# A change to a kernel

A Trainium2 kernel in Tile. Each change is traced through the code before it is run; then its result is given, and at the end why.

## The inputs

From the reference program:

~~~python
D_MODEL = 1024
BATCH = 1
SEQ = 2048
DEPTH = 1
MIX_WIDTH = D_MODEL
SB_WIDTH = D_MODEL // 2
SB_HEADS = 8
SB_HEAD_DIM = SB_WIDTH // SB_HEADS
POOL_WIDTH = MIX_WIDTH - SB_WIDTH
POOL_WINDOWS = (2, 4, 8, 16)
POOL_GROUPS = len(POOL_WINDOWS)
POOL_GROUP_DIM = POOL_WIDTH // POOL_GROUPS
IN_WIDTH = 3 * SB_WIDTH + POOL_WIDTH
D_FF = -(-8 * D_MODEL // (3 * 256)) * 256
Q_BLOCK = 128
N_MOD = 6
EPS = 1e-6
kernel_name = "hybrid_stickbreak_pool_block"
_drawn_inputs = setup_inputs
def setup_inputs(seed: int = 0) -> dict:
    key = jax.random.key(seed)
    ks = jax.random.split(key, 16)
    f32 = jnp.float32
    def nrm(k, shape, fan_in):
        return jax.random.normal(k, shape, f32) * fan_in ** -0.5
    def gain(k):
        return 1.0 + 0.05 * jax.random.normal(k, (DEPTH, D_MODEL), f32)
    return {
        "x": jax.random.normal(ks[0], (BATCH, SEQ, D_MODEL), f32),
        "c": jax.random.normal(ks[1], (BATCH, D_MODEL), f32),
        "w_cond": nrm(ks[2], (DEPTH, D_MODEL, N_MOD * D_MODEL), D_MODEL),
        "b_cond": 0.01 * jax.random.normal(ks[3], (DEPTH, N_MOD * D_MODEL), f32),
        "g_mix_pre": gain(ks[4]),
        "g_mix_post": gain(ks[5]),
        "w_in": nrm(ks[6], (DEPTH, D_MODEL, IN_WIDTH), D_MODEL),
        "w_pool": nrm(ks[7], (DEPTH, POOL_GROUPS, POOL_GROUP_DIM, POOL_GROUP_DIM), POOL_GROUP_DIM),
        "pool_scale": 1.0 + 0.1 * jax.random.normal(ks[8], (DEPTH, POOL_WIDTH), f32),
        "w_out": nrm(ks[9], (DEPTH, MIX_WIDTH, D_MODEL), MIX_WIDTH),
        "g_ffn_pre": gain(ks[10]),
        "g_ffn_post": gain(ks[11]),
        "w_gate": nrm(ks[12], (DEPTH, D_MODEL, D_FF), D_MODEL),
        "w_up": nrm(ks[13], (DEPTH, D_MODEL, D_FF), D_MODEL),
        "w_down": nrm(ks[14], (DEPTH, D_FF, D_MODEL), D_FF),
    }
def setup_inputs(seed=0):
    import zlib
    import numpy as np
    out = dict(_drawn_inputs(seed))
    spreads = {}
    factors = {'b_cond': 3.724}
    for name, (base, spread) in spreads.items():
        noise = np.random.default_rng([zlib.crc32(name.encode()), seed]).standard_normal(out[name].shape)
        drawn = base * np.exp(spread * noise) if base else spread * noise
        out[name] = __import__('jax').numpy.asarray(drawn.astype(out[name].dtype))
    for name, factor in factors.items():
        out[name] = (out[name] * factor).astype(out[name].dtype)
    return out
~~~

## The kernel

This version passes the check below. Parts that the changes do not touch are left out, as marked.

~~~python
import itertools
from contextlib import ExitStack
import concourse.bass as bass
import concourse.tile as tile
from concourse import mybir
from concourse.masks import make_identity
# ... lines 7 to 13 stand in the diff
PSUM = bass.MemoryType.PSUM
DRAM = bass.MemoryType.DRAM
P = 128
S = 2048
D = 1024
KC = D // P
HK = KC // 2
HEADS = 8
DH = 64
SBW = 512
NG = 4
DFF = 2816
NF = DFF // P
TB = 512
NTB = S // TB
# ... lines 29 to 36 stand in the diff
LOAD_AT = (-20, -8)
SPLIT_AT = ((-14, -11, -8, -5), (-8, -6, -4, -2))
@with_exitstack
def block_kernel(ctx, tc, x, c, w_cond, b_cond, g_mix_pre, g_mix_post, w_in, w_pool,
                 pool_scale, w_out, g_ffn_pre, g_ffn_post, w_gate, w_up, w_down, out):
    nc = tc.nc
    xf = x[0]
    of = out[0]
# ... lines 45 to 47 left out
    def raw(ap):
        return ap.bitcast(F32)
    def split(hi, lo, src, low=nc.vector):
        nc.scalar.copy(hi, src)
        low.tensor_tensor(lo, src, raw(hi), ALU.subtract)
    def rows(w):
        return w.rearrange("(kc p) n -> p kc n", p=P)
    def mm3(ps, terms, first=True, last=True):
        n = len(terms)
        for i, ((lh, ll), (rh, rl)) in enumerate(terms):
# ... lines 58 to 63 stand in the diff
    dram = ctx.enter_context(tc.tile_pool(name="dram", bufs=1, space=DRAM))
    const = ctx.enter_context(tc.tile_pool(name="const", bufs=1))
    def dt(name, shape):
        return dram.tile(shape, F32, tag=name, name=name)
    qd = [[dt(f"qd{i}_{tb}", [2, P, TB]) for tb in range(NTB)] for i in range(4)]
    kd = [[dt(f"kd{i}_{tb}", [2, P, TB]) for tb in range(NTB)] for i in range(4)]
    vd = [dt(f"vd{i}", [TB, HEADS, P]) for i in range(NTB)]
    mtd = [dt(f"mtd{i}", [KC, P, TB]) for i in range(NTB)]
    mld = [dt(f"mld{i}", [HK, P, TB]) for i in range(NTB)]
    x1d = [dt(f"x1d{i}", [P, D]) for i in range(NT)]
    h2d = [dt(f"h2d{i}", [P, KC, P]) for i in range(NT)]
    ga = [{n: dt(f"ga{sb}{n}", [P, NF // 2, TB]) for n in ("a11", "a12", "s1", "s2", "s3", "s4", "a22")} for sb in range(2)]
    f0d = [dt(f"f0d{i}", [P, TB]) for i in range(NT // 2)]
    lated = {n: [dt(f"late{n}{i}", [P, 4, P]) for i in range(4)] for n in ("t1", "t4")}
    td = {n: dt(f"td{n}", [P, NF // 2, TB]) for n in ("t1", "t2", "t3", "t4")}
# ... lines 79 to 81 left out
    ident = const.tile([P, P], F32, tag="ident", name="ident")
    make_identity(nc, ident)
# ... lines 84 to 87 left out
    def ft(tag, name, shape=(P, TB)):
        return fx.tile(list(shape), F32, tag=tag, bufs=FT[tag], name=name)
    def rstd_of(pool, ss, name):
        v = pool.tile([P, 1], F32, tag="rs_v", bufs=2, name=f"{name}_v")
        nc.vector.tensor_scalar(v, ss, 1.0 / D, EPS, ALU.mult, ALU.add)
# ... lines 93 to 95 left out
    def modulated_t(pool, new_ps, xs, a, b, name):
        for half in range(2):
            pt = new_ps(f"{name}_pt{half}")
            for j in range(4):
                kc = 4 * half + j
                nc.tensor.transpose(pt[:, j * P:(j + 1) * P], xs[:, kc * P:(kc + 1) * P], ident)
            h32 = ft("tr", f"{name}_h{half}", (P, 4, P)) if pool is fx else pool.tile([P, 4, P], F32, tag="h32", bufs=4, name=f"{name}_h{half}")
            for j in range(4):
                kc = 4 * half + j
                if half:
                    nc.scalar.activation(h32[:, j, :], pt[:, j * P:(j + 1) * P], AF.Identity,
                                         bias=b[:, kc:kc + 1], scale=a[:, kc:kc + 1])
                else:
                    nc.vector.tensor_scalar(h32[:, j, :], pt[:, j * P:(j + 1) * P],
                                            a[:, kc:kc + 1], b[:, kc:kc + 1], ALU.mult, ALU.add)
            yield slice(4 * half, 4 * half + 4), h32
    ph1 = ExitStack()
    order = ExitStack()
    order.enter_context(tc.manual_schedule(engines={ET.PE, ET.Activation, ET.DVE, ET.Pool}))
    psp = ctx.enter_context(tc.tile_pool(name="ps1", bufs=2, space=PSUM, reuse_waits="tile"))
    c1 = open_pool(ph1, "c1")
    wst = open_pool(ph1, "wst", bufs=2)
# ... lines 118 to 139 left out
    halo = [c1.tile([P, 16], F32, tag=f"halo{g}", name=f"halo{g}") for g in range(NG)]
    hts = ExitStack()
    wsp = open_pool(hts, "wsp", bufs=2, side="right")
    ha = open_pool(hts, "ha", side="right")
    hb = open_pool(hts, "hb", side="right")
# ... lines 145 to 177 left out
        ps = t_ps(f"cp{part}").rearrange("p (c n) -> p c n", n=64)
# ... lines 179 to 185 left out
        hi, lo = (tokp.tile([P, D], F32R, tag=tag, name=f"gs{part}{tag}") for tag in ("xt", "xs"))
# ... lines 187 to 189 left out
        for _ in range(4):
# ... lines 191 to 220 left out
        for _ in range(1 if part in (2, 5) else 4):
# ... lines 222 to 228 left out
    def rest_of_cond():
        end = iter(())
        for part in (3, 4, 2, 5):
# ... lines 232 to 237 left out
            end = cond_end(part, acc)
        for _ in end:
            yield
    def normed_rows(tb, j, xs=None, xt=None):
        t0 = tb * TB + j * P
        if xt is None:
            xt = tokp.tile([P, D], F32, tag="xt", name=f"xt{tb}_{j}")
# ... lines 245 to 249 left out
        else:
            nc.scalar.activation(xt, xs, AF.Square, accum_out=ss)
            xt = xs
# ... lines 253 to 257 left out
    def tokens(tb, k, cols=slice(0, TB)):
# ... lines 259 to 264 left out
        ht[tb] = (pool.tile([P, KC, TB], F32R, tag="hi", name=f"hth{tb}"),
                  pool.tile([P, KC, TB], F32R, tag="lo", name=f"htl{tb}"))
    def put_tokens(tb, j, xs):
        hi, lo = ht[tb]
        cols = slice(j * P, (j + 1) * P)
        for kcs, h32 in modulated_t(tokp, t_ps, xs, mods["am"], mods["bm"], f"x{tb}_{j}"):
            eng = nc.gpsimd if kcs.start == 0 else nc.vector
            def low(h=hi[:, kcs, cols], l=lo[:, kcs, cols], src=h32, eng=eng):
                nc.scalar.copy(h, src)
                eng.tensor_tensor(l, src, raw(h), ALU.subtract)
            lows.append(low)
# ... lines 276 to 288 left out
    def store_qk(tb, ps, dst, name):
        pool, tag, bufs = (tokp, "e", 2) if tb < 2 else (wst, "e", 1)
        both = pool.tile([P, 2, TB], F32R, tag=tag, bufs=bufs, name=f"{name}_{tb}")
        split(both[:, 0], both[:, 1], ps)
        nc.sync.dma_start(dst[tb].rearrange("l p t -> p l t"), raw(both))
    def pool_ops(tb, ps, g):
# ... lines 295 to 299 left out
        def take():
            if m is None:
                nc.scalar.copy(u[:, 16:], ps)
            else:
                nc.scalar.mul(u[:, 16:], ps, 1.0 / win)
                nc.scalar.copy(m, ps)
# ... lines 306 to 313 stand in the diff
            cur = up.tile([P, 16 + TB], F32, tag=f"us{n % 2}", name=f"us{g}_{tb}_{step}")
            yield lambda: (nc.gpsimd if attending else nc.vector).tensor_tensor(cur[:, ahead:], prev[:, ahead:],
                                                  prev[:, ahead - step:16 + TB - step], ALU.add)
            prev, step, ahead, n = cur, 2 * step, ahead + 2 * step, n + 1
        if m is None:
            m = up.tile([P, TB], F32, tag="um", name=f"um{g}_{tb}")
        def mean():
# ... lines 321 to 324 left out
            nc.vector.scalar_tensor_tensor(m, prev[:, 16:], 1.0 / win, u[:, 16:], ALU.mult, ALU.subtract)
            if tb == 0:
                first = up.tile([P, 16], F32, tag="uf", name=f"uf{g}")
                nc.vector.tensor_tensor(first[:, 0:win], prev[:, 16:16 + win], rcnt[:, 0:win], ALU.mult)
                nc.vector.tensor_tensor(m[:, 0:win], first[:, 0:win], u[:, 16:16 + win], ALU.subtract)
# ... lines 330 to 332 left out
    attending = False
# ... lines 334 to 344 left out
    def chunk_load(chunk, th, pair=None, w32=None):
        kind, m = chunk
        nm = f"w{kind}{m}_{th}"
        if w32 is None:
            w32 = wst.tile([P, KC, P], F32, tag="w32", name=f"{nm}_32")
        n0 = base[kind] + m * P
        nc.sync.dma_start(w32, rows(w_in)[:, :, n0:n0 + P])
        return (w32, *(pair or (wsp.tile([P, KC, P], F32R, tag="wh", name=f"{nm}_h"),
                                wsp.tile([P, KC, P], F32R, tag="wl", name=f"{nm}_l"))))
    def chunk_split(c, part):
        ks = slice(2 * part, 2 * part + 2)
        split(c[1][:, ks, :], c[2][:, ks, :], c[0][:, ks, :], nc.gpsimd)
    def pieces(th, chunks, tasks, loaded):
        loaded = dict(enumerate(loaded))
        todo = {}
        for n in {n: 0 for n, _ in tasks if n not in loaded}:
            at = KC * [n for n, _ in tasks].index(n)
            todo.setdefault(at + LOAD_AT[th], []).append((n, None))
# ... lines 363 to 367 left out
        for i, (n, tb) in enumerate(tasks):
            kind, m = chunks[n]
            ps = mm_ps(f"{kind}{m}_{tb}", attending)
            for k in range(KC):
# ... lines 372 to 375 left out
                mm3(ps, [((w[1][:, k, :], w[2][:, k, :]), tokens(tb, k))],
                    first=k == 0, last=k == KC - 1)
# ... lines 378 to 388 left out
    def take_chunk(chunk, tb, ps):
        kind, m = chunk
        if kind == "u":
            ops = pool_ops(tb, ps, m)
# ... lines 393 to 396 left out
    def v_pieces(wvs, pool):
        for tb in (1, 0, 2, 3):
            for j in range(4):
                ps = mm_ps(f"v{tb}_{j}")
                cols = slice(j * P, (j + 1) * P)
                for k in range(KC):
                    mm3(ps, [(tokens(tb, k, cols), (wvs[0][:, k, :], wvs[1][:, k, :]))],
                        first=k == 0, last=k == KC - 1)
# ... lines 405 to 417 left out
        for n, _ in enumerate(main):
# ... lines 419 to 422 left out
        for ops, _, _ in sides:
# ... lines 424 to 427 left out
    early = [hb.tile([P, 4, D], F32, tag=tag, name=f"early_{tag}") for tag in ("hi", "lo")]
# ... lines 429 to 431 left out
    turned = hc.tile([P, KC, TB], F32, tag="hi", name="turned")
    wcs = hc.tile([P, 4, 2, TB], F32, tag="lo", name="wcs")
# ... lines 434 to 442 left out
    halves = [slice(half * TB, (half + 1) * TB) for half in range(2)]
# ... lines 444 to 472 left out
        ps = t_ps(f"am_columns{half}").rearrange("p (c n) -> p c n", n=64)
# ... lines 474 to 486 left out
        hi, lo = tokens(tb, kc)
        a, b = mods["am"][:, kc:kc + 1], mods["bm"][:, kc:kc + 1]
        h32 = tokp.tile([P, TB], F32, tag="h32", bufs=4, name=f"h{tb}_{kc}")
        nc.scalar.activation(hi, src, AF.Identity, bias=b, scale=a)
# ... lines 491 to 506 left out
        if (n, tb) not in first_ps:
            first_ps[n, tb] = first_banks.get((n, tb), z_ps)(f"first{n}_{tb}")
        ps = first_ps[n, tb]
# ... lines 510 to 527 left out
    raws = hb.tile([P, 4, D], F32, tag="hi", name="raws")
    sums.append(psum("z0", 1, "am1"))
    def early_chunk(n):
        loaded.append(chunk_load(chunks[n], 0, [tokp.tile([P, KC, P], F32R, tag=("xs", "xt")[n - 2], name=f"early{n}{l}") for l in "hl"],
# ... lines 532 to 565 left out
    for scale in scales:
# ... lines 567 to 573 left out
    spare = hc.tile([P, 4, D], F32, tag="hi", name="spare")
    rest = rest_of_cond()
    for scale in scales:
# ... lines 577 to 582 left out
    ht[1] = [hb.tile([P, 2, HK, TB], F32R, tag="hi", name="ht1a"), hc.tile([P, 2, HK, TB], F32R, tag="lo", name="ht1b")]
# ... lines 584 to 615 left out
    def v_weight_ops():
        condst.close()
        pool = open_pool(pro, "wv", bufs=2, side="right")
        wvs.extend((pool, pool.tile([P, KC, SBW], F32R, tag="wvh", bufs=1, name="wvh"),
                    pool.tile([P, KC, SBW], F32R, tag="wvl", bufs=1, name="wvl")))
        for j in range(4):
            cols = slice(j * P, (j + 1) * P)
# ... lines 623 to 625 left out
            for part in range(4):
                ks = slice(2 * part, 2 * part + 2)
# ... lines 628 to 632 left out
    def pool_map_ops():
# ... lines 634 to 637 left out
        for g in range(NG):
            wp.append([pool.tile([P, P], F32R, tag=f"wp{n}{g}", bufs=1, name=f"wp{n}{g}") for n in "hl"])
            pt = t_ps(f"wpt{g}")
            nc.tensor.transpose(pt[:, 0:P], p32[:, g], ident)
            nc.vector.tensor_scalar_mul(p32[:, g], pt[:, 0:P], colv[:, 64 + g:65 + g])
            yield
            split(*wp[g], p32[:, g])
            yield
    def out_weight_ops():
        w32 = hc.tile([P, KC, TB], F32, tag="hi", name="wo32")
        parts = hc.tile([P, 2, 4, TB], F32R, tag="lo", name="wo_parts")
        jobs = [(k, half) for k in (4, 5, 6, 7, 0, 1, 2, 3) for half in range(2)]
        def load(i):
            k, half = jobs[i]
            nc.sync.dma_start(w32[:, i % KC], w_out[k * P:(k + 1) * P, half * TB:(half + 1) * TB])
        def store(i):
            k, half = jobs[i]
            for l in range(2):
                nc.sync.dma_start(wod[k][l][:, half * TB:(half + 1) * TB], raw(parts[:, l, i % 4]))
        for i in range(4):
            load(i)
        for _ in range(4):
            yield
        pss = {}
        for i in range(len(jobs) + 1):
            if i < len(jobs):
                split(parts[:, 0, i % 4], parts[:, 1, i % 4], w32[:, i % KC], (nc.gpsimd, nc.vector)[i % 2])
                if jobs[i][0] < 4:
                    store(i)
# ... lines 667 to 679 stand in the diff
    def first_filler_ops():
        for part in range(4):
            chunk_split(first_filler, part)
            yield
    weave(v_pieces(wvs[1:], wvs[0]), [(token_ops(2), 30, 3), (token_ops(3), 62, 3), (pool_map_ops(), 2, 2), (out_weight_ops(), 34, 2), (first_filler_ops(), 20, 4)])
    drain_small()
    pro.close()
    att = open_pool(ph1, "att", bufs=2)
    qkp = open_pool(ph1, "qk", bufs=2)
    kv = {}
    def block_loads(h, tb):
# ... lines 691 to 697 stand in the diff
            half = slice(l * DH, (l + 1) * DH)
            nc.sync.dma_start(raw(qt[half]), qd[hp][tb][:, r, :].rearrange("l d t -> d l t"))
            nc.sync.dma_start(raw(kt[half]), kd[hp][tb][l, r, :])
# ... lines 701 to 743 stand in the diff
        lo0 = i0 * P
        nm = f"{h}_{tb}_{sc}_{b}"
        wt = t_ps(f"wt{nm}")
        for i in range(i0, 4):
            nc.tensor.transpose(wt[:, i * P:(i + 1) * P], wss[u][i][:, b * P:(b + 1) * P], ident)
        wh = att.tile([P, TB], F32R, tag="wth", bufs=4, name=f"wth{nm}")
        wl = att.tile([P, TB], F32R, tag="wtl", bufs=4, name=f"wtl{nm}")
        split(wh[:, lo0:], wl[:, lo0:], wt[:, lo0:])
        return wh, wl, lo0
    def values_step(u, b, wh, wl, lo0):
        h, tb, sc = u
        hp, j = h // 2, h % 2
        first = sc == tb and b == 0
        last = sc == 0 and b == 3
        if first:
            avs[h, tb] = av_ps(f"av{h}_{tb}")
        av = avs[h, tb]
        vb = kv[h, sc][1][:, b, :]
        nc.tensor.matmul(av[:, lo0:], vb, wh[:, lo0:], start=first, stop=False)
        nc.tensor.matmul(av[:, lo0:], vb, wl[:, lo0:], start=False, stop=last)
        if last:
            end = (h, tb) == (HEADS - 1, NTB - 1)
            o1 = (up if end else wsp).tile([P, TB], F32, tag="um" if end else "o1", bufs=1, name=f"o1_{h}_{tb}")
            nc.scalar.copy(o1, av)
            for part, dst in enumerate((mtd, mld)):
                (nc.scalar if end else nc.sync).dma_start(dst[tb][hp, j * DH:(j + 1) * DH, :], o1[part * DH:(part + 1) * DH])
    def unit_loads(u):
        h, tb, sc = u
        if sc == tb:
# ... lines 773 to 777 left out
    def fillers():
        yield from pieces(1, chunks, tasks, [first_filler])
        while small or urgent:
            run_small()
            yield
    tasks = [(n, tb) for n in range(len(chunks) - 2) for tb in (2, 3)]
    tasks += [(n, tb) for tb in (2, 3) for n in (len(chunks) - 2, len(chunks) - 1)]
    fill = fillers()
# ... lines 786 to 793 stand in the diff
    START = 34
    for _ in range(START):
        next(fill)
# ... lines 797 to 810 stand in the diff
            nc.sync.dma_start(raw(wo[wo_next][l]), wod[wo_next][l])
        wo_next += 1
    SEQUENCE = [sb * NT // 2 + half * 4 + i for sb in range(2) for i in range(4) for half in range(2)]
    mixed = {}
    f_ps = bank_cycle("z0", "z1", "z2", "mm", "w0", "w1", "a0", "a1")
    def mix_load(T):
        tb, cols = T // 4, slice((T % 4) * P, (T % 4 + 1) * P)
        m32 = (wst if T in SEQUENCE[:2] else op0).tile([P, KC, P], F32, tag="w32", name=f"m32_{T}")
        nc.sync.dma_start(m32, mtd[tb][:, :, cols].rearrange("k p t -> p k t"))
        if T in SEQUENCE[:2]:
            if not l32s:
                both = wst.tile([P, 2, TB], F32R, tag="e", bufs=1, name="l32s")
                l32s.extend(raw(both[:, n]).rearrange("p (k t) -> p k t", k=HK) for n in range(2))
# ... lines 824 to 828 left out
    def mix_add(T, m32, l32):
        nc.gpsimd.tensor_tensor(m32[:, 0:HK], m32[:, 0:HK], l32, ALU.add)
        return T, m32
    def mix_split(T, m32):
        mh = wsp.tile([P, KC, P], F32R, tag="wh", name=f"mh_{T}")
        ml = wsp.tile([P, KC, P], F32R, tag="wl", name=f"ml_{T}")
        for half in range(2):
            ks = slice(4 * half, 4 * half + 4)
            split(mh[:, ks], ml[:, ks], m32[:, ks])
        return T, mh, ml
    def mix_products(T, mh, ml):
        pss = []
        for nh in range(2):
            cs2 = slice(nh * TB, (nh + 1) * TB)
            pss.append(f_ps(f"mix{T}_{nh}"))
            for k in range(KC):
                mm3(pss[nh], [((mh[:, k, :], ml[:, k, :]), (wo[k][0][:, cs2], wo[k][1][:, cs2]))],
                    first=k == 0, last=k == KC - 1)
                yield
        mixed[T] = pss
    FIRST_LOADS = (len(steps) - 14, len(steps) - 10)
    FIRST_SPLITS = (len(steps) - 3, len(steps) + 2)
    FIRST_ADDS = (len(steps) - 6, len(steps) - 1)
    PER_STEP = 3
    firsts, products, l32s = [], [], []
    def mix_pieces(count):
        while products and count:
            if next(products[0], 0) == 0:
                products.pop(0)
            else:
                count -= 1
    waiting = []
    spent = 0.0
    for n in range(len(steps) + OFF):
        begun = None
        if len(waiting) > LAG:
            begun = waiting.pop(0)
# ... lines 866 to 882 stand in the diff
        goal = START + (N_PIECES - START) * spent / (4 * sum(area[:END]))
        while fill is not None and taken < goal:
            taken += 1
            if next(fill, 0) == 0:
# ... lines 887 to 894 left out
        if n in FIRST_LOADS:
            firsts.append(mix_load(SEQUENCE[FIRST_LOADS.index(n)]))
        if n in FIRST_SPLITS:
            products.append(mix_products(*mix_split(*firsts.pop(0))))
        if n in FIRST_ADDS:
            firsts[0] = mix_add(*firsts[0])
        if n >= len(steps):
# ... lines 902 to 906 left out
    order.close()
    ph1.close()
    ring = open_pool(ctx, "ring", bufs=RB)
# ... lines 910 to 914 left out
        used[0] += 1
        pool = fx if fx is not None and used[0] % (RB + 1) == 0 else ring
        return [pool.tile([P, TB], F32R, tag=f"w{n}", bufs=1 if pool is fx else RB, name=f"{name}_{n}") for n in "hl"]
    def new_ops(pool, sb, names):
# ... lines 919 to 925 stand in the diff
    ops = new_ops(open_pool(h2st, "ops0"), 0, EARLY)
    op2st = ExitStack()
    op0 = open_pool(op2st, "op0")
    op = open_pool(op2st, "op2", bufs=2)
    gm = op.tile([P, D], F32, tag="gm", bufs=1, name="gm")
    nc.sync.dma_start(gm, gmd)
    def after_mix(T):
        pss = mixed.pop(T)
        xt = op.tile([P, D], F32, tag="xt", name=f"xr{T}")
        nc.sync.dma_start(xt, xf[T * P:(T + 1) * P, :])
        ss = op.tile([P, 2], F32, tag="ss", name=f"mss{T}")
        x1 = op.tile([P, D], F32, tag="x1", name=f"x1_{T}")
        halves = [slice(nh * TB, (nh + 1) * TB) for nh in range(2)]
        for nh in range(2):
            nc.scalar.activation(x1[:, halves[nh]], pss[nh], AF.Square, accum_out=ss[:, nh:nh + 1])
        nc.vector.tensor_tensor(ss[:, 0:1], ss[:, 0:1], ss[:, 1:2], ALU.add)
# ... lines 942 to 951 stand in the diff
        return xs
    held_rows = {}
    def put_h2(T, xs, pool=None):
        i, second = T % NTS % HK, T % NTS >= HK
        cols = slice(i * P, (i + 1) * P)
        for kcs, h32 in modulated_t(pool or op, f_ps, xs, mods["af"], mods["bf"], f"f{T}"):
            nc.sync.dma_start(h2d[T][:, kcs, :], h32)
# ... lines 959 to 961 left out
            if not second:
                n = "b11" if low_k else "b21"
                put(ops, n, cols, h32)
# ... lines 965 to 967 left out
            else:
                t3, t2 = held_rows["b12"], held_rows["b11"]
                nc.vector.tensor_tensor(t3, h32, t3, ALU.subtract)
                put(ops, "t3", cols, t3)
                nc.vector.tensor_tensor(t2, t3, t2, ALU.add)
                put(ops, "t2", cols, t2)
                for n, t in (("t1", h32), ("t4", held_rows["b21"])):
                    nc.gpsimd.tensor_tensor(t, t, t2, ALU.subtract)
                    nc.sync.dma_start(lated[n][i], t)
    steps = []
# ... lines 978 to 982 left out
    def matrix(kind, src, sb, j, take):
# ... lines 984 to 986 left out
        def load():
            pool = ring if kind == "g" else fx
            st["w32"] = w32 = pool.tile([P, 2, KC, P], F32, tag="w32", bufs=1, name=f"{name}_32")
            for i, f in enumerate((j, j + HF)):
                (nc.scalar if turn_back else nc.sync).dma_start(w32[:, i], rows(src)[:, :, f * P:(f + 1) * P])
            st["a11"], st["a12"], st["s1"], st["a22"] = quarters(w32)
        def s3():
            st["s3"] = ft("sr", f"{name}_s3")
            nc.gpsimd.tensor_tensor(st["s3"], st["a11"], st["s1"], ALU.subtract)
        def s1():
            nc.gpsimd.tensor_tensor(st["s1"], st["s1"], st["a22"], ALU.add)
        def s2():
            st["s2"] = ft("sr", f"{name}_s2")
# ... lines 1000 to 1023 left out
                st["ps"] = ps = f_ps(f"{t}_{name}")
# ... lines 1025 to 1041 left out
    def gate_up(sb, j):
# ... lines 1043 to 1049 left out
        def take_up(i, tb, ps, rest):
            s = ss[i, tb]
            u = ft("cu", f"cu{sb}_{j}_{i}{tb}")
            nc.vector.tensor_tensor(u, ps, rest, ALU.add)
            nc.gpsimd.tensor_tensor(s, s, u, ALU.mult)
# ... lines 1055 to 1058 left out
            s3, s2, s4 = (ft("gs", f"g{n}{sb}_{j}") for n in ("s3", "s2", "s4"))
            def sums():
                for n, t, x, y, op in (("s3", s3, a11, s, ALU.subtract), ("s1", s, s, a22, ALU.add),
# ... lines 1062 to 1065 left out
            if j == HF - 1:
                slow.append(sums())
# ... lines 1068 to 1072 left out
        if sb == 0 and j > 0:
            for i, at in [(j - 1, {HF - 2: 7, HF - 1: 1}.get(j, 10))] + [(j, 9)] * (j == HF - 1):
                for n, op in zip((8, 5, 4, 2, 0), down_sums(i)):
                    r[at].ahead.append((n, op))
        return r
    def combine(eng, b11, b12, b21, b22):
        for n, t, x, y, op in (("t3", b12, b22, b12, ALU.subtract), ("t2", b11, b12, b11, ALU.add),
                               ("t1", b22, b22, b11, ALU.subtract), ("t4", b21, b21, b11, ALU.subtract)):
            eng.tensor_tensor(t, x, y, op)
            yield n, t
    def down_sums(j):
        st = []
        def load():
            for i, n0 in ((j, 0), (j, TB), (j + HF, 0), (j + HF, TB)):
                st.append(ft("tr", f"wd{i}_{n0}"))
                nc.sync.dma_start(st[-1], w_down[i * P:(i + 1) * P, n0:n0 + TB])
            st.append(combine(nc.gpsimd, *st))
# ... lines 1090 to 1092 left out
        return [load] + [one] * 4
    def raw_tokens(tags, sb, i):
        r = []
        for n, tag in enumerate(tags):
            t = ft(tag, f"hs{sb}_{i}_{n}", (P, HK, P))
            half, k = n % 2, n // 2 * HK
# ... lines 1099 to 1120 stand in the diff
        yield
    def token_operands():
        raw = raw_tokens(["sr"] * 4, 1, 0)
        yield
        for i in range(HK):
            cols = slice(i * P, (i + 1) * P)
            b11, b12, b21, b22 = raw
            for n, t in (("b11", b11), ("b21", b21), ("b22", b22)):
                put(ops, n, cols, t)
                yield
            for n, t in combine(nc.gpsimd, *raw):
                yield
                put(ops, n, cols, t)
            if i + 1 < HK:
                raw = raw_tokens(["sr"] * 4, 1, i + 1)
                yield
    def down(sb, dn):
        st = {}
        slots = ["s"] * 4 + ["u2", "u2", "u3", "u3"]
        wd_rows = w_down.rearrange("(i j p) n -> i p j n", p=P, i=2)
        quads = []
        def start():
            st["gf"] = gf = ft("gf", f"gf{sb}", (P, D))
            nc.sync.dma_start(gf, gfd)
            st["ss"] = dn().tile([P, NTS, 2], F32, tag="fss", bufs=1, name=f"fss{sb}")
            for n in ("v", "u"):
                st[n] = [ft(slots.pop(0), f"y{sb}_{n}{i}") for i in range(HK)]
        def add_block(ps, i, j, g, w):
            cols = slice(i * P, (i + 1) * P)
            mm3(ps, [((g[0][:, cols], g[1][:, cols]), w)], first=j == 0, last=j == HF - 1)
        def phase(n, a, b, parts, held=0):
# ... lines 1152 to 1157 left out
            def chunk(j):
                name = f"{sb}{n}_{j}"
                def load_g():
                    m = min(QF, HF - held - j)
                    t = (ring, fx)[len(quads) % 2].tile([P, 4, TB], F32, tag="w32", bufs=1, name=f"g{name}")
                    quads.append(t)
                    ph["gq", j // QF] = t
                    nc.sync.dma_start(t[:, 0:m], ga[sb][a][:, j:j + m, :])
                def load_w():
                    ph["w", j] = t = ft("tr", f"w{name}")
# ... lines 1168 to 1177 left out
                        ph["ps"] = [f_ps(f"dn{sb}{n}_{i}") for i in range(HK)]
# ... lines 1179 to 1189 left out
            if held:
                raw = {}
                def load_held(kind, rows_of):
                    raw[kind] = t = dn().tile([P, held, TB], F32, tag=f"r{kind}", bufs=1, name=f"r{kind}{sb}{n}")
# ... lines 1194 to 1218 left out
        def add(t, ps, rest):
            nc.vector.tensor_tensor(t, ps, rest, ALU.add)
        def half_done(t, row, half, junk, eng=nc.gpsimd):
# ... lines 1222 to 1228 left out
            st["x1", row] = [row_tile(tag, "x1b", row) for tag in ("cu", "s")]
# ... lines 1230 to 1243 left out
        def finish_half(row, c, half):
            r = st["ss"][:, row, 0:1]
            T = sb * NTS + row
            x1 = st["x1", row][half]
# ... lines 1248 to 1268 left out
        def p2_done(i, ps):
            first_half_done(i, ps)
            if sb:
                r = st["ss"][:, i, 0:1]
                nc.vector.tensor_scalar(r, r, 1.0 / D, EPS, ALU.mult, ALU.add)
# ... lines 1274 to 1277 left out
        def p6(i, ps):
            add(st["u"][i], ps, st["u"][i])
        def p7(i, ps):
            add(st["v"][i], ps, st["u"][i])
# ... lines 1282 to 1288 left out
        def p4(i, ps):
            add(st["v"][i], ps, st["v"][i])
# ... lines 1291 to 1298 left out
        def p3_weigh(i, ps):
            nc.vector.tensor_tensor(st["u"][i], st["u"][i], st["gf"][:, TB:], ALU.mult)
# ... lines 1301 to 1305 left out
        for n, a, b, parts in (
# ... lines 1307 to 1310 left out
                ("p5", "s1", "t1", [p6, p5, p5_done]),
                ("p4", "a22", "t4", [p4, lambda i, ps: half_done(st["v"][i], HK + i, 0, ps), lambda i, ps: norm(HK + i), p4_end]),
                ("p3", "s4", "b22", [p6, p3_done, lambda i, ps: norm(i), p3_end])):
            r += phase(n, a, b, parts, HELD if sb and n == "p3" else 0)
        r[0].ahead.append((0, start))
        return r
    dnst = ExitStack()
    pools = {}
# ... lines 1319 to 1324 stand in the diff
        def last():
            h2st.close()
            pools[1] = open_pool(dnst, "dn1")
        r = []
        for sb in range(2):
            for j in range(HF):
                r += gate_up(sb, j)
            d = down(sb, lambda sb=sb: pools[sb])
            d[0].ahead.insert(0, (0, last if sb else switch))
# ... lines 1334 to 1337 left out
    steps, ops1_at = halves()
    ahead = {}
    for n, s in enumerate(steps):
        for k, do in s.ahead:
            ahead.setdefault(max(n - k, -1), []).append(do)
    split_to = 0
    def split_up_to(n):
        nonlocal split_to
        while split_to < len(steps) and sum(s.pairs for s in steps[n:split_to + 1]) <= PAIRS:
            steps[split_to].split()
            split_to += 1
    late = []
    def produce(T):
        nonlocal fx, split_to
        if T == SEQUENCE[-1]:
            ahead[-1].pop(0)()
            while split_to < 2:
                steps[split_to].split()
                split_to += 1
        if T not in mixed:
            for _ in mix_products(*mix_split(*mix_add(*mix_load(T)))):
                pass
# ... lines 1360 to 1378 stand in the diff
    for n, s in enumerate(steps):
        for do in ahead.get(n, []):
            do()
        s.ps = s.mm()
# ... lines 1383 to 1385 left out
        if n in sides:
            side = sides[n]()
# ... lines 1388 to 1390 left out
        elif side is not None and (n < HF or n % 4) and next(side, 0) == 0:
            side = None
        for k, do in s.take:
            takes.setdefault(n + k, []).append(do)
# ... lines 1395 to 1397 left out
    order2.close()
    dnst.close()
# ... lines 1400 to 1402 left out
def kernel(**inputs):
# ... lines 1404 to 1408 left out
    for name in _INS:
        a = _np.ascontiguousarray(inputs[name])
        arrays[f"in_{name}_dram"] = a
        args.append(nc.dram_tensor(f"in_{name}_dram", a.shape, mybir.dt.from_np(a.dtype), kind="ExternalInput").ap())
# ... lines 1413 to 1417 left out
~~~

## The check

Each version is built for the chip and then run in the instruction-level simulator with its race detector on. The run must end, and the outputs must be finite and agree with the reference within bounds. A version can fail by a data race, a semaphore race, a deadlock, NaN or inf, wrong values, a read of memory that it has not written, or a refusal by the build. The simulator fills memory that was never written with NaN and refuses most reads of bytes that still belong to an earlier tile. Tile gives a tile its slot at its first write; tiles of one tag take their slots in the order in which the code first writes them, while other ready work may be reordered; a deadlock over slots is found when the kernel is built.

## Change 1, to the kernel above

~~~diff
--- before.py
+++ after.py
@@ -7,7 +7,6 @@
 from concourse._compat import with_exitstack
 F32 = mybir.dt.float32
 F32R = mybir.dt.float32r
-BF16 = mybir.dt.bfloat16
 AF = mybir.ActivationFunctionType
 ALU = mybir.AluOpType
 ET = mybir.EngineType
@@ -29,8 +28,8 @@
 NT = S // P
 EPS = 1e-6
 LAG = 2
-OFF = 11
-PRB = 3
+OFF = 7
+PRB = 6
 FT = {"sr": 4, "p1": 1, "u2": 2, "u3": 2, "u4": 1, "cu": 2, "s": 6, "gs": 3, "tr": 4, "gf": 1}
 PAIRS, HELD = 6, 4
 RB = PAIRS - 1
@@ -58,6 +57,12 @@
             nc.tensor.matmul(ps, lh, rh, start=first and i == 0, stop=False)
             nc.tensor.matmul(ps, lh, rl, start=False, stop=False)
             nc.tensor.matmul(ps, ll, rh, start=False, stop=last and i == n - 1)
+    def mm3_late(ps, terms, first=True, last=True):
+        for i, ((lh, ll), (rh, _)) in enumerate(terms):
+            nc.tensor.matmul(ps, lh, rh, start=first and i == 0, stop=False)
+            nc.tensor.matmul(ps, ll, rh, start=False, stop=False)
+        for i, ((lh, _), (_, rl)) in enumerate(terms):
+            nc.tensor.matmul(ps, lh, rl, start=False, stop=last and i == len(terms) - 1)
     def open_pool(stack, name, bufs=1, side=None):
         kw = {"side": side} if side else {}
         return stack.enter_context(tc.tile_pool(name=name, bufs=bufs, reuse_waits="tile", **kw))
@@ -306,8 +311,8 @@
             if tb == 2:
                 nc.scalar.mul(u[:, 0:16], halo[g], 1.0 / win)
             else:
-                nc.gpsimd.tensor_copy(u[:, 0:16], halo[g])
-            nc.gpsimd.tensor_copy(halo[g], u[:, TB:TB + 16])
+                (nc.gpsimd if attending else nc.vector).tensor_copy(u[:, 0:16], halo[g])
+            (nc.gpsimd if attending else nc.vector).tensor_copy(halo[g], u[:, TB:TB + 16])
         yield take
         prev, step, ahead, n = u, 1, 1, 0
         while step < win:
@@ -667,13 +672,15 @@
             if i + 4 < len(jobs):
                 load(i + 4)
             yield
+            if i == 0:
+                yield
             if i in pss:
                 split(parts[:, 0, (i - 2) % 4], parts[:, 1, (i - 2) % 4], pss[i])
                 store(i - 2)
                 yield
             if i and jobs[i - 1][0] >= 4:
                 pss[i + 1] = av_ps(f"wf{i}")
-                mm3(pss[i + 1], [(wp[jobs[i - 1][0] - 4], (parts[:, 0, (i - 1) % 4], parts[:, 1, (i - 1) % 4]))])
+                mm3_late(pss[i + 1], [(wp[jobs[i - 1][0] - 4], (parts[:, 0, (i - 1) % 4], parts[:, 1, (i - 1) % 4]))])
                 yield
     wp = []
     first_filler = chunk_load(("q", 0), 1)
@@ -691,7 +698,7 @@
         hp, j = h // 2, h % 2
         r = slice(j * DH, (j + 1) * DH)
         kt = qkp.tile([P, TB], F32R, tag="kt", bufs=6, name=f"kt{h}_{tb}")
-        vt = att.tile([P, 4, P], F32R, tag="vt", bufs=7, name=f"vt{h}_{tb}")
+        vt = att.tile([P, 4, P], F32R, tag="vt", bufs=6, name=f"vt{h}_{tb}")
         kv[h, tb] = kt, vt
         qt = qkp.tile([P, 2, TB], F32R, tag="qt", name=f"qt{h}_{tb}")
         for l in range(2):
@@ -701,43 +708,37 @@
         nc.sync.dma_start(raw(vt), vd[tb][:, h, :].rearrange("(b p) e -> p b e", p=P))
         return qt
     qts, carries, avs, wss = {}, {}, {}, {}
-    scans, run = [], {}
-    def weights_step(u, i, group):
+    scans = []
+    def weights_step(u, i):
         h, tb, sc = u
+        diag = sc == tb
         kt, qt = kv[h, sc][0], qts[h, tb]
-        L = (i + 1) * P if sc == tb else TB
-        low = (sc - group[-1]) * TB
+        L = (i + 1) * P if diag else TB
         nm = f"{h}_{tb}_{sc}_{i}"
         z = z_ps(f"z{nm}")
         keys = kt[:, 0:L]
         nc.tensor.matmul(z[:, 0:L], qt[:, 0, i * P:(i + 1) * P], keys, start=True, stop=False)
         nc.tensor.matmul(z[:, 0:L], qt[:, 1, i * P:(i + 1) * P], keys, start=False, stop=True)
-        w = att.tile([P, TB], F32, tag="w", bufs=OFF + 9, name=f"w{nm}")
-        nc.scalar.activation(w[:, 0:L], z[:, 0:L], AF.Sigmoid, scale=0.125)
-        if sc == group[0]:
-            run["pr"] = att.tile([P, 2 * TB + 1], F32, tag="pr", bufs=PRB, name=f"pr{nm}")
-            run["parts"] = []
-        pr = run["pr"]
-        nc.scalar.activation(pr[:, low:low + L], z[:, 0:L], AF.Sigmoid, scale=-0.125)
-        run["parts"].append((u, w, low, L))
-        if sc == group[-1]:
-            scans.append((tb, i, group, pr, run["parts"], nm))
-    def scan_step(tb, i, group, pr, parts, nm):
-        diag = group[0] == tb
-        N = parts[0][2] + parts[0][3]
+        sg = att.tile([P, TB], F32, tag="sg", bufs=5, name=f"sg{nm}")
+        nc.scalar.activation(sg[:, 0:L], z[:, 0:L], AF.Sigmoid, scale=0.125)
+        pr = att.tile([P, TB + 1], F32, tag="pr", bufs=PRB, name=f"pr{nm}")
+        nc.scalar.activation(pr[:, 0:L], z[:, 0:L], AF.Sigmoid, scale=-0.125)
+        scans.append((u, i, pr, sg, L, nm))
+    def scan_step(u, i, pr, sg, L, nm):
+        diag = u[1] == u[2]
         carry = carries.pop(i, None)
         if carry is None:
-            nc.gpsimd.memset(pr[:, N:N + 1], 0.0)
+            nc.gpsimd.memset(pr[:, L:L + 1], 0.0)
         else:
-            nc.gpsimd.tensor_copy(pr[:, N:N + 1], carry)
-        nc.vector.tensor_tensor_scan(pr[:, 0:N][:, ::-1], pr[:, 0:N][:, ::-1], begin[:, 2 * TB - N:][:, ::-1],
+            nc.gpsimd.tensor_copy(pr[:, L:L + 1], carry)
+        nc.vector.tensor_tensor_scan(pr[:, 0:L][:, ::-1], pr[:, 0:L][:, ::-1], begin[:, TB - L:][:, ::-1],
                                      zero if carry is None else carry, ALU.mult, ALU.max if diag else ALU.bypass)
-        if group[-1]:
+        if u[2]:
             carries[i] = att.tile([P, 1], F32, tag=f"carry{i}", bufs=2, name=f"carry{nm}")
             nc.gpsimd.tensor_copy(carries[i], pr[:, 0:1])
-        for u, w, low, L in parts:
-            nc.gpsimd.tensor_tensor(w[:, 0:L], w[:, 0:L], pr[:, low + 1:low + L + 1], ALU.mult)
-            wss.setdefault(u, []).append(w)
+        w = att.tile([P, TB], F32, tag="w", bufs=OFF + 4, name=f"w{nm}")
+        nc.gpsimd.tensor_tensor(w[:, 0:L], sg[:, 0:L], pr[:, 1:L + 1], ALU.mult)
+        wss.setdefault(u, []).append(w)
     def turn_step(u, b):
         h, tb, sc = u
         i0 = b if sc == tb else 0
@@ -786,8 +787,6 @@
     N_PIECES = 9 * 2 * len(chunks) + 10
     units = [(h, tb, sc) for h in range(HEADS) for tb in range(NTB) for sc in range(tb, -1, -1)]
     area = [2.5 if tb == sc else 4.0 for _, tb, sc in units]
-    groups = [(h, tb, g) for h in range(HEADS) for tb in range(NTB)
-              for g in ([(2,), (1, 0)] if tb == 2 else [(sc, sc - 1) if sc else (sc,) for sc in range(tb, -1, -2)])]
     wo, wo_next = [], 0
     HB_FREE = N_PIECES - 10 - 18 + 1
     END = 78
@@ -797,14 +796,10 @@
     taken = START
     attending = True
     begin = psum("z2", 1, "begin")
-    nc.vector.memset(begin, 0.0)
-    begin = begin.bitcast(BF16)
-    ident16 = att.tile([P, P], BF16, tag="ident16", bufs=1, name="ident16")
-    nc.vector.tensor_copy(ident16, ident)
-    nc.tensor.transpose(begin[:, 2 * TB - P:], ident16, ident16)
+    nc.vector.memset(begin[:, 0:TB - P], 0.0)
+    nc.vector.tensor_copy(begin[:, TB - P:], ident)
     z_ps, t_ps, av_ps, mm_only = bank_cycle(*('z0', 'z1')), bank_cycle(*('w0', 'w1', 'a1')), bank_cycle(*('a0',)), bank_cycle(*('mm',))
-    steps = [((h, tb, sc), i, g) for h, tb, g in groups for i in range(4) for sc in g]
-    turns = [((h, tb, sc), b) for h, tb, g in groups for sc in g for b in range(4)]
+    steps = [(u, i) for u in units for i in range(4)]
     def wo_load():
         nonlocal wo_next
         for l in range(2):
@@ -866,17 +861,16 @@
             if begun[1] or begun[0][1] != begun[0][2]:
                 values_step(*begun)
                 begun = None
-        due = bool(scans)
         if n < len(steps):
-            u, i, group = steps[n]
+            u, i = steps[n]
             if i == 0:
                 unit_loads(u)
-            weights_step(u, i, group)
+            weights_step(u, i)
             spent += 2.5 if u[1] == u[2] else 4.0
-        if due:
+        if len(scans) > 1 or n >= len(steps) and scans:
             scan_step(*scans.pop(0))
         if n >= OFF:
-            u, b = turns[n - OFF]
+            u, b = steps[n - OFF]
             waiting.append((u, b, *turn_step(u, b)))
         if begun is not None:
             values_step(*begun)
@@ -919,7 +913,8 @@
         return {n: (pool.tile([P, HK, TB], F32R, tag=f"{n}h", bufs=1, name=f"{n}h{sb}"),
                     pool.tile([P, HK, TB], F32R, tag=f"{n}l", bufs=1, name=f"{n}l{sb}")) for n in names}
     EARLY = ("b11", "b21", "t2", "t3")
-    LATE = ("t1", "t4", "b22")
+    LATE = ("b22", "t1", "t4")
+    b22st = ExitStack()
     def put(ops, n, cols, src, low=nc.vector):
         split(ops[n][0][:, :, cols], ops[n][1][:, :, cols], src, low)
     h2st = ExitStack()
@@ -942,10 +937,15 @@
         r = rstd_of(op, ss[:, 0:1], f"mr{T}")
         for nh in range(2):
             nc.vector.scalar_tensor_tensor(x1[:, halves[nh]], pss[nh], r, gm[:, halves[nh]], ALU.mult, ALU.mult)
-            nc.gpsimd.tensor_tensor(x1[:, halves[nh]], x1[:, halves[nh]], xt[:, halves[nh]], ALU.add)
-        nc.sync.dma_start(x1d[T], x1)
+            eng = nc.vector if T == SEQUENCE[-1] else nc.gpsimd
+            eng.tensor_tensor(x1[:, halves[nh]], x1[:, halves[nh]], xt[:, halves[nh]], ALU.add)
+        end = T == SEQUENCE[-1]
+        if not end:
+            nc.sync.dma_start(x1d[T], x1)
         s2 = op.tile([P, 1], F32, tag="s2", name=f"s2_{T}")
         nc.scalar.activation(xt, x1, AF.Square, accum_out=s2)
+        if end:
+            nc.scalar.dma_start(x1d[T], x1)
         r2 = rstd_of(op, s2, f"fr{T}")
         xs = ft("gf", f"x1s{T}", (P, D)) if T == SEQUENCE[-1] else xt
         nc.vector.tensor_scalar_mul(xs, x1, r2)
@@ -1099,22 +1099,24 @@
             nc.sync.dma_start(t, h2d[sb * NTS + half * HK + i][:, k:k + HK, :])
             r.append(t)
         return r
+    late_slots = ["tr"] * 4 + ["gs"] * 3 + ["u4"]
+    late_todo = [(n, i) for n in LATE for i in range(HK)]
+    late_raw = []
+    def late_load(count):
+        for n, i in late_todo[len(late_raw):len(late_raw) + count]:
+            t = ft(late_slots[len(late_raw) % len(late_slots)], f"{n}{i}_raw", (P, HK, P))
+            nc.sync.dma_start(t, lated[n][i] if n in lated else h2d[HK + i][:, HK:KC, :])
+            late_raw.append((n, i, t))
+    late_done = [0]
+    def late_put():
+        n, i, t = late_raw[late_done[0]]
+        late_done[0] += 1
+        put(ops, n, slice(i * P, (i + 1) * P), t)
+        late_load(1)
     def late_operands():
-        slots = ["tr"] * 4 + ["gs"] * 3 + ["u4"]
-        todo = [(n, i) for n in LATE for i in range(HK)]
-        raw = []
-        def load():
-            if len(raw) < len(todo):
-                n, i = todo[len(raw)]
-                t = ft(slots[len(raw) % len(slots)], f"{n}{i}_raw", (P, HK, P))
-                nc.sync.dma_start(t, lated[n][i] if n in lated else h2d[HK + i][:, HK:KC, :])
-                raw.append(t)
-        for _ in slots:
-            load()
-        for m, (n, i) in enumerate(todo):
-            put(ops, n, slice(i * P, (i + 1) * P), raw[m])
-            load()
-            if m % 2:
+        while late_done[0] < len(late_todo):
+            late_put()
+            if late_done[0] % 2 == 0:
                 yield
         yield
         put_h2(*late.pop(0), fx)
@@ -1319,6 +1321,7 @@
     def halves():
         def switch():
             nonlocal ops, h2st
+            b22st.close()
             h2st.close()
             h2st = ExitStack()
             ops = new_ops(open_pool(h2st, "ops1"), 1, EARLY + LATE)
@@ -1360,19 +1363,24 @@
         if T == SEQUENCE[-1]:
             hts.close()
             fx = open_pool(ctx, "fx", side="right")
+            pools[0] = open_pool(ctx, "dn0", side="right")
             ahead[-1].pop(3)()
+            ops.update(new_ops(open_pool(b22st, "ops0c", side="right"), 0, LATE[:1]))
     for n, T in enumerate(SEQUENCE):
         late.append((T, after_mix(T)))
+        if T == SEQUENCE[-1]:
+            late_load(2 * HK)
         if T != SEQUENCE[-1]:
             produce(SEQUENCE[n + 1])
         if len(late) > 1:
             put_h2(*late.pop(0))
+    for _ in range(HK):
+        late_put()
     op2st.close()
     order2 = ExitStack()
     order2.enter_context(tc.manual_schedule(engines={ET.PE, ET.Activation, ET.DVE, ET.Pool}))
-    pools[0] = open_pool(ctx, "dn0", side="right")
     sides = {0: late_operands, ops1_at: token_operands}
-    ops.update(new_ops(open_pool(h2st, "ops0b"), 0, LATE))
+    ops.update(new_ops(open_pool(h2st, "ops0b"), 0, LATE[1:]))
     takes, side, slow = {}, None, []
     for do in ahead.pop(-1):
         do()
~~~

### Trace

1. Diff in order.
- `BF16` goes. `OFF` 11→7, `PRB` 3→6.
- `mm3_late` is new.
- The `halo` copies move from Pool to DVE when `attending` is false.
- `out_weight_ops` gains a yield at i == 0 and calls `mm3_late`.
- `vt` bufs go 7→6.
- `weights_step` and `scan_step` work per unit: `sg` 5 bufs, `pr` [P, 513] 6 bufs, `w` 11 bufs.
- `begin` becomes fp32 in bank z2.
- `steps` also serves as turns.
- `LATE` is reordered, and `b22st` holds a right-side pool `ops0c`.
- `after_mix` changes engine and DMA queue for the last T.
- `late_load` and `late_put` are hoisted, and `dn0` opens earlier.

2. `begin`: is every word written before the scan? Columns 0:384 are memset and 384:512 receive `ident`, both by DVE in fp32. That is legal, since the Trainium skill (PSUM page) asks for 4-byte VectorE writes. The scan reads `begin[:, TB - L:]`. For L=128 this is columns 384:512; for L=512 it is 0:512. The identity therefore lands on the last 128 keys. For query p in block i the state is 0 right of the diagonal, max(0,1)=1 on it, then a running product. `w[k] = sg[k]*pr[k+1]` gives 0 at k=q and `sg` at k=q-1, which is the strict causal form. Off the diagonal `ALU.bypass` ignores `begin`. The scan has one tensor input in PSUM and one in SBUF. Values hold.

3. Carry: `carries.pop(i, None)` at sc == tb must be None. It is set only `if u[2]`, so sc=0 sets nothing and the next tb starts clean. For tb=3 the scans 3, 2, 1 set it and 2, 1, 0 pop it. `pr[:, L]` is memset to 0 or receives the carry before `pr[:, 1:L+1]` is read. All 513 columns in use are written.

4. Scan timing: at n=0 `scans` has length 1 and no scan runs. At n=1 step 0 is scanned, at n=40 step 39, and at n=len(steps) the last one through the `or` arm. Unit k needs steps 4k..4k+3, scanned by n=4k+4; its turn 0 comes at n=4k+7. `wss[u]` is complete.

5. Slots under the manual order. `w` for step s+11 is first written at n=s+12. The turn that last reads step s=4k is at n=4k+10, before 4k+12. For s=4k+3 the figures are 4k+10 against 4k+15. `sg` and `pr` die in their own scan, one trip after birth, so 5 and 6 slots suffice. No cycle.

6. `vt` at 6: vt(h+1,2) needs a slot that one of head h's tiles has left; the last of them to be read is vt(h,0), in `values_step` for (h,3,0), b=3. With that unit numbered k, the turn is at n=4k+10 and the value step about 4k+13. Unit (h+1,2,2) starts at n=4k+16. Could an earlier prefetch close a cycle? Its DMA would wait on a value step that needs nothing from the new load. The lines in `unit_loads` are partly left out, but no circular edge appears.

7. `mm3_late` with one term issues hi·hi (start), lo·hi, hi·lo (stop). The sum is the same and `first_mm` comes on the first matmul of the bank. The extra yield only delays the map product, so `wp` cannot be read earlier than before.

8. `halo`: `take` reads `attending` when it runs, as the neighbouring lambda does. Operands are fp32 SBUF, legal on DVE, and the tile dependencies follow the engine. The copy out of `halo` is still traced before its overwrite.

9. Tail: `range(len(steps) + OFF)` has 7 trailing trips, still past `FIRST_SPLITS` at len+2. The second mix product may be unfinished at loop end: 7×3=21 pieces against 32. Lines 902 to 906 are left out, so whether they drain it is not shown. The final scan at n=len is traced before any product piece of that trip that could take z2.

10. Late loads: `late_load(8)` at T=15 reads `h2d[4..7]` for b22 and `lated["t1"][0..3]`. `SEQUENCE` writes T=0,4,1,5,2,6,3,7 first, and `put_h2(7)` ran long before. The eight raws take tr×4, gs×3 and u4. Four `late_put` calls free the tr slots and load t4 0..3 there. `late_operands` then makes 8 puts in 4 yields where 12 took 6, so later `tr` and `gs` users wait less. ops b22 exists in `ops0c` before the puts; t1 and t4 exist in `ops0b` before theirs.

11. Stack order: right holds fx, dn0, ops0c. `switch` closes `b22st` first, top of the right side. Left is ring, ops0, then op0 and op2 closed, then ops0b.

12. Space while op0 and op2 are open with ops0c, in bytes. ring 5·2·2048+8192=28672. ops0 65536. op2: gm 4096, xt 8192, x1 8192, h32 8192, 28672 plus small tiles. op0 w32 4096. fx: 25·2048+4096+8192+4096=67584. ops0c 16384. Sum 210944, against about 212,800 (about 208 KiB). That leaves about 1,900 for const, small tiles and whatever op0's left-out lines (824 to 828) hold for `l32`. A 2048-byte `l32` in op0 would overrun it; its pool is not printed. The later phase with ops0b replaces 32768 of op0+op2 by 32768 of operands and was already carried, at the same total as before.

13. `after_mix` at T=15: the x1d store on the ACT queue follows `Square`. It reads `x1`, complete from DVE. The later reader of `x1d` is tracked through DRAM tiles.

14. Weighing: arithmetic, slots and dependencies close. The riskiest new access is the early b22 load, closed by `put_h2` having written `h2d[4..7]` many trips before. The remaining exposure is the build's space with `ops0c` beside op0 and op2, which the printed lines leave just inside. A pass is the more likely forecast, with a space refusal as the main alternative.

Verdict before the run: it passes the check (chance of passing: 63 in 100).

### Result

The version passed the check. It also gave the right result on a Trainium2 chip.

## Why change 1 passed

A near version deadlocked:

~~~text
DeadlockException: Deadlock detected!
Tile wo_hahi_9811 (needed by I-9813, InstDMACopy from kernel.py::812) is waiting for a slot of tag 'hi' of pool 'ha' (bufs=1); all of that tag's slots are held by hth3_2146.
Tile wo_halo_9812 (needed by I-9814, InstDMACopy from kernel.py::812) is waiting for a slot of tag 'lo' of pool 'ha' (bufs=1); all of that tag's slots are held by htl3_2147.
Tile wo_hbhi_8903 (needed by I-8905, InstDMACopy from kernel.py::812) is waiting for a slot of tag 'hi' of pool 'hb' (bufs=1); all of that tag's slots are held by hth2_1849.
[cut]
~~~

From that version to this one (the hunks that bear on the fault; 6 others are left out):

~~~diff
--- before.py
+++ after.py
@@ -30,6 +29,6 @@
 EPS = 1e-6
 LAG = 2
-OFF = 11
-PRB = 10
+OFF = 7
+PRB = 6
 FT = {"sr": 4, "p1": 1, "u2": 2, "u3": 2, "u4": 1, "cu": 2, "s": 6, "gs": 3, "tr": 4, "gf": 1}
 PAIRS, HELD = 6, 4
@@ -702,10 +709,10 @@
         return qt
     qts, carries, avs, wss = {}, {}, {}, {}
-    scans, run = [], {}
-    def weights_step(u, i, group):
+    scans = []
+    def weights_step(u, i):
         h, tb, sc = u
+        diag = sc == tb
         kt, qt = kv[h, sc][0], qts[h, tb]
-        L = (i + 1) * P if sc == tb else TB
-        low = (sc - group[-1]) * TB
+        L = (i + 1) * P if diag else TB
         nm = f"{h}_{tb}_{sc}_{i}"
         z = z_ps(f"z{nm}")
@@ -713,31 +720,24 @@
         nc.tensor.matmul(z[:, 0:L], qt[:, 0, i * P:(i + 1) * P], keys, start=True, stop=False)
         nc.tensor.matmul(z[:, 0:L], qt[:, 1, i * P:(i + 1) * P], keys, start=False, stop=True)
-        sg = att.tile([P, TB], F32, tag="sg", bufs=6, name=f"sg{nm}")
+        sg = att.tile([P, TB], F32, tag="sg", bufs=5, name=f"sg{nm}")
         nc.scalar.activation(sg[:, 0:L], z[:, 0:L], AF.Sigmoid, scale=0.125)
-        if sc == group[0]:
-            run["pr"] = att.tile([P, 2 * TB + 1], F32, tag="pr", bufs=PRB, name=f"pr{nm}")
-            run["parts"] = []
-        pr = run["pr"]
-        nc.scalar.activation(pr[:, low:low + L], z[:, 0:L], AF.Sigmoid, scale=-0.125)
-        run["parts"].append((u, sg, low, L))
-        if sc == group[-1]:
-            scans.append((tb, i, group, pr, run["parts"], nm))
-    def scan_step(tb, i, group, pr, parts, nm):
-        diag = group[0] == tb
-        N = parts[0][2] + parts[0][3]
+        pr = att.tile([P, TB + 1], F32, tag="pr", bufs=PRB, name=f"pr{nm}")
+        nc.scalar.activation(pr[:, 0:L], z[:, 0:L], AF.Sigmoid, scale=-0.125)
+        scans.append((u, i, pr, sg, L, nm))
+    def scan_step(u, i, pr, sg, L, nm):
+        diag = u[1] == u[2]
         carry = carries.pop(i, None)
         if carry is None:
-            nc.gpsimd.memset(pr[:, N:N + 1], 0.0)
+            nc.gpsimd.memset(pr[:, L:L + 1], 0.0)
         else:
-            nc.gpsimd.tensor_copy(pr[:, N:N + 1], carry)
-        nc.vector.tensor_tensor_scan(pr[:, 0:N][:, ::-1], pr[:, 0:N][:, ::-1], begin[:, 2 * TB - N:][:, ::-1],
+            nc.gpsimd.tensor_copy(pr[:, L:L + 1], carry)
+        nc.vector.tensor_tensor_scan(pr[:, 0:L][:, ::-1], pr[:, 0:L][:, ::-1], begin[:, TB - L:][:, ::-1],
                                      zero if carry is None else carry, ALU.mult, ALU.max if diag else ALU.bypass)
-        if group[-1]:
+        if u[2]:
             carries[i] = att.tile([P, 1], F32, tag=f"carry{i}", bufs=2, name=f"carry{nm}")
             nc.gpsimd.tensor_copy(carries[i], pr[:, 0:1])
-        for u, sg, low, L in parts:
-            w = pr[:, low + 1:low + L + 1]
-            nc.gpsimd.tensor_tensor(w, sg[:, 0:L], w, ALU.mult)
-            wss.setdefault(u, []).append(w)
+        w = att.tile([P, TB], F32, tag="w", bufs=OFF + 4, name=f"w{nm}")
+        nc.gpsimd.tensor_tensor(w[:, 0:L], sg[:, 0:L], pr[:, 1:L + 1], ALU.mult)
+        wss.setdefault(u, []).append(w)
     def turn_step(u, b):
         h, tb, sc = u
@@ -788,6 +788,4 @@
     units = [(h, tb, sc) for h in range(HEADS) for tb in range(NTB) for sc in range(tb, -1, -1)]
     area = [2.5 if tb == sc else 4.0 for _, tb, sc in units]
-    groups = [(h, tb, g) for h in range(HEADS) for tb in range(NTB)
-              for g in ([(2,), (1, 0)] if tb == 2 else [(sc, sc - 1) if sc else (sc,) for sc in range(tb, -1, -2)])]
     wo, wo_next = [], 0
     HB_FREE = N_PIECES - 10 - 18 + 1
@@ -799,12 +797,8 @@
     attending = True
     begin = psum("z2", 1, "begin")
-    nc.vector.memset(begin, 0.0)
-    begin = begin.bitcast(BF16)
-    ident16 = att.tile([P, P], BF16, tag="ident16", bufs=1, name="ident16")
-    nc.vector.tensor_copy(ident16, ident)
-    nc.tensor.transpose(begin[:, 2 * TB - P:], ident16, ident16)
+    nc.vector.memset(begin[:, 0:TB - P], 0.0)
+    nc.vector.tensor_copy(begin[:, TB - P:], ident)
     z_ps, t_ps, av_ps, mm_only = bank_cycle(*('z0', 'z1')), bank_cycle(*('w0', 'w1', 'a1')), bank_cycle(*('a0',)), bank_cycle(*('mm',))
-    steps = [((h, tb, sc), i, g) for h, tb, g in groups for i in range(4) for sc in g]
-    turns = [((h, tb, sc), b) for h, tb, g in groups for sc in g for b in range(4)]
+    steps = [(u, i) for u in units for i in range(4)]
     def wo_load():
         nonlocal wo_next
@@ -868,15 +862,14 @@
                 values_step(*begun)
                 begun = None
-        due = bool(scans)
         if n < len(steps):
-            u, i, group = steps[n]
+            u, i = steps[n]
             if i == 0:
                 unit_loads(u)
-            weights_step(u, i, group)
+            weights_step(u, i)
             spent += 2.5 if u[1] == u[2] else 4.0
-        if due:
+        if len(scans) > 1 or n >= len(steps) and scans:
             scan_step(*scans.pop(0))
         if n >= OFF:
-            u, b = turns[n - OFF]
+            u, b = steps[n - OFF]
             waiting.append((u, b, *turn_step(u, b)))
         if begun is not None:
~~~

The easiest place to break is the life of the weight tiles under the manual schedule. Here `w = att.tile([P, TB], F32, tag="w", bufs=OFF + 4, name=f"w{nm}")` separates them from `pr`. `pr` dies in its own scan, so 6 slots are ample. `w` has 11 slots: the tile of step 4k+11 is written at n=4k+12, and the last turn reading step 4k is at n=4k+10.

The near version wrote `w = pr[:, low + 1:low + L + 1]`, so each `pr` slot stayed held until its turns, with `OFF = 11` and `PRB = 10`. Counted by hand: steps 0 to 3 take 4 slots, the pair in steps 4 to 11 takes 4, steps 12 to 15 take 4, and n=16, 18 take two more. Allocation 15, at n=20, needs the fifth tile's slot, whose last turn is n=22. The scores' ACT write waits, and PE's later transposes sit behind `z` matmuls needing banks that ACT must drain.

The printed message names only `wo` tiles waiting on `hth3`, `htl3` and `hth2`, and is cut. Likely these are consequences: the filler products that read the tokens never finish. The rule is Tile's slot rule, with the issue order from the code. The passing kernel before the change was protected by a separate `w` with `OFF + 9` slots.

The trace in hindsight. Step 5 decided it: `w` freed at 4k+10 against 4k+12 (and 4k+15 for step 4k+3), with `sg` and `pr` dying in their own scan. The counts recomputed include 4k+13 against 4k+16 for `vt`, 8 puts in 4 yields, and 210944 bytes. Step 6 rested partly on left-out lines of `unit_loads`; step 9 left the drain of the second mix product open; step 12 left `l32`'s pool and the constants open. The result settles these for this version: it builds, drains and fits, and the chip result was right. The second fault feared, a space refusal, is not in this version.

To carry over. When a result is written in place into a scan buffer, or moved out of one, recount that buffer's slots against its last transposing reader in the manual issue order, including the step where single-unit and paired groups alternate.
